# A change to a kernel

A Trainium2 kernel in raw Bass for eight cores. Each change is traced through the code before it is run; then its result is given, and at the end why.

## The inputs

From the reference program:

~~~python
D_MODEL = 1024
BATCH = 1
SEQ = 512
DEPTH = 1
N_ATTN_HEADS = 8
HEAD_DIM = 64
ATTN_WIDTH = N_ATTN_HEADS * HEAD_DIM
MOBA_BLOCK = 256
MOBA_TOPK = 3
MOBA_Q_BLOCK = 64
N_SGU_GROUPS = 8
SGU_GROUP_DIM = 64
SGU_WIDTH = N_SGU_GROUPS * SGU_GROUP_DIM
SGU_CHUNK = 128
D_FF = 2816
CONV_WIDTH = 3
N_MOD = 6
EPS = 1e-6
IN_WIDTH = 3 * ATTN_WIDTH + 2 * SGU_WIDTH + 2 * D_MODEL
kernel_name = 'hybrid_moba_gmlp_convffn_adaln'
_drawn_inputs = setup_inputs
def setup_inputs(seed: int = 0) -> dict:
    key = jax.random.key(seed)
    ks = jax.random.split(key, 18)
    def nrm(k, shape, scale):
        return jax.random.normal(k, shape, jnp.float32) * scale
    L = DEPTH
    return {
        'x': nrm(ks[0], (BATCH, SEQ, D_MODEL), 1.0),
        'c': nrm(ks[1], (BATCH, D_MODEL), 1.0),
        'w_mod': nrm(ks[2], (L, D_MODEL, N_MOD * D_MODEL), 0.5 * D_MODEL ** -0.5),
        'b_mod': nrm(ks[3], (L, N_MOD * D_MODEL), 0.02),
        'g_mix': 1.0 + nrm(ks[4], (L, D_MODEL), 0.05),
        'w_in': nrm(ks[5], (L, D_MODEL, IN_WIDTH), D_MODEL ** -0.5),
        'g_sgu': 1.0 + nrm(ks[6], (L, SGU_WIDTH), 0.05),
        'w_sgu_s': nrm(ks[7], (L, N_SGU_GROUPS, SGU_CHUNK, SGU_CHUNK), SGU_CHUNK ** -0.5),
        'b_sgu_s': 1.0 + nrm(ks[8], (L, N_SGU_GROUPS, SGU_CHUNK), 0.1),
        'w_attn_br': nrm(ks[9], (L, ATTN_WIDTH, D_MODEL), ATTN_WIDTH ** -0.5),
        'w_sgu_br': nrm(ks[10], (L, SGU_WIDTH, D_MODEL), SGU_WIDTH ** -0.5),
        'w_out': nrm(ks[11], (L, D_MODEL, D_MODEL), D_MODEL ** -0.5),
        'g_ffn': 1.0 + nrm(ks[12], (L, D_MODEL), 0.05),
        'w_up': nrm(ks[13], (L, D_MODEL, 2 * D_FF), D_MODEL ** -0.5),
        'w_conv': nrm(ks[14], (L, CONV_WIDTH, 2 * D_FF), CONV_WIDTH ** -0.5),
        'b_conv': nrm(ks[15], (L, 2 * D_FF), 0.02),
        'w_down': nrm(ks[16], (L, D_FF, D_MODEL), D_FF ** -0.5),
        'g_final': 1.0 + nrm(ks[17], (D_MODEL,), 0.05),
    }
def setup_inputs(seed=0):
    import zlib
    import numpy as np
    out = dict(_drawn_inputs(seed))
    spreads = {}
    factors = {'b_mod': 2.904,
     'g_mix': 6.102,
     'g_sgu': 8.0,
     'b_sgu_s': 5.113,
     'g_ffn': 4.069,
     'b_conv': 8.0}
    for name, (base, spread) in spreads.items():
        noise = np.random.default_rng([zlib.crc32(name.encode()), seed]).standard_normal(out[name].shape)
        drawn = base * np.exp(spread * noise) if base else spread * noise
        out[name] = jnp.asarray(drawn.astype(out[name].dtype))
    for name, factor in factors.items():
        out[name] = (out[name] * factor).astype(out[name].dtype)
    return out
~~~

## The kernel

This version passes the check below. Parts that the changes do not touch are left out, as marked.

~~~python
from contextlib import ExitStack
import concourse.bass as bass
from concourse import mybir
P = 128
CORES = 8
D_MODEL, SEQ, HEADS, HEAD_DIM = 1024, 512, 8, 64
WIDTH = HEADS * HEAD_DIM
GROUPS, CHUNK = 8, 128
D_FF = 2816
EPS = 1e-6
KC = D_MODEL // P
WC = WIDTH // P
FC = D_FF // P
TT = SEQ // P
OWN = SEQ // CORES
HALO = 2
ROWS = OWN + HALO
WINDOW = CHUNK + OWN
FIRST = WINDOW - ROWS
LATER = WINDOW - P
N = 512
MASKED = -3.0e38
TILE = 2 * N
BLOCKS = TILE // P
T_KV = 0
T_Q = T_KV + KC
T_VS = T_Q + WC
T_U = T_VS + KC // 2
T_GATES = T_U + WC
T_BRANCH = T_GATES + 2 * KC
T_OUT = T_BRANCH + 2 * KC // 2
T_UP = T_OUT + KC
UP_GROUPS = FC // 2
BEHIND = 2
UP_AT = [T_UP + 4 * g + 2 * max(0, g - BEHIND) for g in range(UP_GROUPS)]
DOWN_AT = [UP_AT[g + BEHIND] + 4 if g + BEHIND < UP_GROUPS else UP_AT[-1] + 6 + 2 * (g + BEHIND - UP_GROUPS)
           for g in range(UP_GROUPS)]
TILES = T_UP + 3 * FC
PAIR = 2
SLOTS = 16
UNDER_WAY = 5
SHIFT_M, SCALE_M, GATE_M, SHIFT_F, SCALE_F, GATE_F = (KC * n for n in range(6))
MODS = [at + k for k in range(KC) for at in (SCALE_M, SHIFT_M)]
MODS += [at + k for at in (GATE_M, SCALE_F, SHIFT_F, GATE_F) for k in range(KC)]
STREAM = []
late = iter(range(2 * KC, 6 * KC))
def more(*what, mods=0):
    STREAM.extend([*what, *(("mod", next(late)) for _ in range(mods))])
# ... lines 49 to 61 left out
PLACE = {what: n for n, what in enumerate(STREAM)}
UP_BANKS = (0, 1, 6, 7)
OUT_BANKS = (2, 3, 7)
DOWN_BANK, OWN_BANK, GATE_BANK, GAIN_BANK = 2, 3, 4, 5
LAST = 2
LAST_BANKS = (GATE_BANK, GAIN_BANK, 0)
PARTS = [slice(0, N // 2), slice(N // 2, 3 * N // 4), slice(3 * N // 4, N)]
HALVES = [slice(n * N // 2, (n + 1) * N // 2) for n in range(2)]
C_BMOD = 0
C_GMIX = C_BMOD + 6 * KC
C_GFFN = C_GMIX + KC
C_WCONV = C_GFFN + KC
C_BCONV = C_WCONV + 3 * 2 * FC
C_GSGU = C_BCONV + 2 * FC
C_GFINAL = C_GSGU + WC
C_KEEP = C_GFINAL + KC
C_ROW = C_KEEP + 1
N_COLS = C_ROW + 1
F32 = mybir.dt.float32
ALU = mybir.AluOpType
ACT = mybir.ActivationFunctionType
def decoder_slice(nc, xT, cols_in, c_in, stream, w_near, w_far, few_in, out):
    with ExitStack() as ctx:
        def sem(name):
            return ctx.enter_context(nc.semaphore(name))
        def sb(name, shape):
            return ctx.enter_context(nc.sbuf_tensor(name, shape, F32))
# ... lines 89 to 92 left out
        vs = sb("vs", [P, 2, WIDTH])
        vs_squares = sb("vs_squares", [P, 2, WIDTH])
        spatial = sb("spatial", [P, 2, GROUPS + 1, ROWS])
# ... lines 96 to 107 left out
        small = sb("small", [P, 24])
# ... lines 109 to 123 left out
        pair = sb("pair", [P, P])
        bank = [ctx.enter_context(nc.psum_tensor(f"bank{n}", [P, N], F32)) for n in range(8)]
        def square(k):
            return (kT, v)[k // WC][:, k % WC]
        def turned(b):
            return bank[b][:, :WC * ROWS].rearrange("p (c r) -> p c r", r=ROWS)
        def out_bank(c):
            return bank[OUT_BANKS[c % 3]][:, :ROWS]
        diagonal = kT.rearrange("p c (n q) -> p (c n) q", q=P)
        own_tok, gate_tok, gain_tok, final = (v[:, n] for n in range(4))
# ... lines 134 to 136 left out
        x_landed = [sem(f"x_landed{n}") for n in range(4)]
        sgu_landed = sem("sgu_landed")
        few_landed = sem("few_landed")
        few_spread = sem("few_spread")
# ... lines 141 to 150 left out
        c_spread = sem("c_spread")
        c_ready = sem("c_ready")
        own_saved = sem("own_saved")
        squared = sem("squared")
        summed_four = sem("summed_four")
        squares_summed = sem("squares_summed")
        root_ready = sem("root_ready")
        normed = sem("normed")
        mod_ready = sem("mod_ready")
        h_ready = sem("h_ready")
        kv_done = sem("kv_done")
        k_ready = sem("k_ready")
        v_ready = sem("v_ready")
        qT_ready = sem("qT_ready")
        vs_ready = sem("vs_ready")
        vs_mean_ready = sem("vs_mean_ready")
        vs_root_ready = sem("vs_root_ready")
        vs_normed = sem("vs_normed")
        spatial_masked = sem("spatial_masked")
        u_ready = sem("u_ready")
        spatial_done = sem("spatial_done")
        gated = sem("gated")
        scores_done = sem("scores_done")
        scores_masked = sem("scores_masked")
        exp_done = sem("exp_done")
        probs_ready = sem("probs_ready")
        probs_turned = sem("probs_turned")
        probsT_ready = sem("probsT_ready")
        heads_done = sem("heads_done")
        attn_ready = sem("attn_ready")
        gate_ready = sem("gate_ready")
# ... lines 182 to 193 left out
        down_in = sem("down_in")
        pair_built = sem("pair_built")
        diagonal_ready = sem("diagonal_ready")
        spread_done = sem("spread_done")
# ... lines 198 to 202 left out
        def wait_landed(engine, what):
            entry = PLACE[what] // PAIR
            engine.wait_ge(landed[entry % SLOTS], 16 * (entry // SLOTS + 1))
        def wait_tiles(engine, t):
            engine.wait_ge(tile_done, t)
        def lies_at(what):
            place = PLACE[what]
            return ring[:, place // PAIR % SLOTS, place % PAIR * TILE:(place % PAIR + 1) * TILE]
        def tile_at(t):
            return lies_at(("tile", t))
        block = ctx.enter_context(nc.Block())
        @block.sync
        def _(sp):
            def load_x(n):
                chunks = slice(n * KC // 4, (n + 1) * KC // 4)
                sp.dma_start(h[:, chunks], xT[n]).then_inc(x_landed[n], 16)
            def load(entry):
                if entry >= SLOTS:
                    for of, m in STREAM[(entry - SLOTS) * PAIR:(entry - SLOTS + 1) * PAIR]:
                        sp.wait_ge(mod_used if of == "mod" else tile_done, m + 1)
                if entry >= UNDER_WAY:
                    sp.wait_ge(landed[(entry - UNDER_WAY) % SLOTS], 16 * ((entry - UNDER_WAY) // SLOTS + 1))
                slot = entry % SLOTS
                if entry < len(STREAM) // PAIR - 1:
                    sp.dma_start(ring[:, slot], stream[:, entry]).then_inc(landed[slot], 16)
                else:
                    for n, part in enumerate((slice(0, TILE), *(slice(TILE + 2 * p.start, TILE + 2 * p.stop) for p in PARTS))):
                        sp.dma_start(ring[:, slot, part], stream[:, entry, part]).then_inc(last_landed[n], 16)
            sp.dma_start(c_act[:1], c_in).then_inc(c_landed, 16)
            for n in range(4):
                load_x(n)
            sp.dma_start(cols[:], cols_in).then_inc(cols_landed, 16)
            for entry in range(len(STREAM) // PAIR):
                if entry == PLACE["tile", T_Q] // PAIR:
                    sp.dma_start(spatial[:, 0], w_near).then_inc(sgu_landed, 16)
                    sp.dma_start(spatial[:LATER, 1], w_far).then_inc(sgu_landed, 16)
                    sp.dma_start(few[:], few_in).then_inc(few_landed, 16)
                load(entry)
            for n in range(2):
                sp.wait_ge(out_ready[n], 1)
                sp.dma_start(out[:, HALVES[n]], final[:, HALVES[n]]).then_inc(out_landed, 16)
            sp.wait_ge(out_landed, 32)
        @block.gpsimd
        def _(pool):
            pool.memset(eps[:], EPS).then_inc(consts_built, 1)
            pool.memset(ones[:], 1.0).then_inc(consts_built, 1)
            pool.wait_ge(consts_built, 2)
            pool.affine_select(out=ident[:], in_=ones[:], compare_op=ALU.is_equal, fill=0.0, base=0,
                               pattern=[[-1, P]], channel_multiplier=1).then_inc(consts_built, 1)
            for n in range(4):
                pool.wait_ge(x_landed[n], 16)
            pool.tensor_copy(own[:], h[:, :, FIRST:WINDOW]).then_inc(own_saved, 1)
            pool.wait_ge(consts_built, 3)
            for n, source in enumerate((ident, pair)):
                if n:
                    pool.wait_ge(pair_built, n)
                pool.affine_select(out=pair[:], in_=source[:], compare_op=ALU.not_equal, fill=1.0, base=OWN * (1 - 2 * n),
                                   pattern=[[-1, P]], channel_multiplier=1).then_inc(pair_built, 1)
            halves_at = dict(pattern=[[1, P]], fill=0.0, compare_op=ALU.is_ge)
            pool.affine_select(out=half_of[:], in_=ones[:2], base=0, channel_multiplier=-(P // 2), **halves_at).then_inc(half_built, 1)
# ... lines 263 to 266 left out
            pool.wait_ge(cols_landed, 16)
            for of, (source, at) in enumerate(((cols, C_GFINAL), (mod, GATE_F))):
                pool.wait_ge(mod_ready, KC + 2 + of)
                for c in range(KC):
                    pool.tensor_scalar(diagonal[:, of * KC + c], ident[:], source[:, at + c:at + c + 1], None, ALU.mult) \
                        .then_inc(diagonal_ready, 1)
        @block.scalar
        def _(act):
            for k in range(0, KC, 2):
                act.wait_ge(x_landed[k // 2], 16)
                act.activation(square(k), h[:, k], ACT.Square).then_inc(squared, 1)
                if k >= WC:
                    n = (k - WC) // 2
                    act.wait_ge(c_spread, n + 1)
                    act.activation(c_act[:, n * N:(n + 1) * N], bank[1 + n][:], ACT.Silu).then_inc(c_ready, 1)
            act.wait_ge(squares_summed, 1)
            act.wait_ge(consts_built, 1)
            act.activation(rstd[:], bank[0][:], ACT.Sqrt, scale=1.0 / D_MODEL, bias=eps[:]).then_inc(root_ready, 1)
            for k in range(KC):
                act.wait_ge(normed, k + 1)
                act.wait_ge(mod_ready, k + 1)
                act.activation(h[:, k], h[:, k], ACT.Identity, scale=gain[:, 0, k:k + 1],
                               bias=mod[:, SHIFT_M + k:SHIFT_M + k + 1]).then_inc(h_ready, 1)
            for c in range(WC):
                act.wait_ge(kv_done, c + 1)
                act.copy(kT[:, c], bank[c][:]).then_inc(k_ready, 1)
            act.wait_ge(few_spread, 2)
            act.copy(bias[:], turned(1)).then_inc(bias_saved, 1)
            wait_tiles(act, T_VS)
            act.activation(qT[:], turned(2), ACT.Copy, scale=HEAD_DIM ** -0.5).then_inc(qT_ready, 1)
            wait_tiles(act, T_U)
            act.activation(vs[:, 0], bank[4][:], ACT.Gelu_apprx_tanh).then_inc(vs_ready, 1)
            act.activation(vs[:LATER, 1], bank[5][:LATER], ACT.Gelu_apprx_tanh).then_inc(vs_ready, 1)
            wait_tiles(act, T_GATES)
            act.activation(u[:], turned(6), ACT.Gelu_apprx_tanh).then_inc(u_ready, 1)
            act.wait_ge(vs_mean_ready, 1)
            act.activation(small[:, 4:6], small[:, 2:4], ACT.Sqrt).then_inc(vs_root_ready, 1)
            for i in range(1 + WC):
                if i:
                    for e in range(2):
                        act.wait_ge(probs_turned, 2 * (i - 1) + e + 1)
                        if i > 1:
                            act.wait_ge(heads_done, i - 1)
                        act.copy(probsT[:, e], turned(2 + e)).then_inc(probsT_ready, 1)
                    wait_tiles(act, T_GATES + WC * i)
                    act.activation(gates[:, (i - 1) * WC:i * WC], turned(4 + (i - 1) % 2), ACT.Tanh, scale=0.5) \
                        .then_inc(gate_ready, 1)
                if i < WC:
                    for e in range(2):
                        act.wait_ge(scores_masked, 2 * i + e + 1)
                        act.activation(probs[:, e], probs[:, e], ACT.Exp, scale=-1.0, bias=small[:ROWS, 8 + e:9 + e],
                                       accum_out=small[:ROWS, 10 + e:11 + e]).then_inc(exp_done, 1)
            act.wait_ge(heads_done, WC)
            act.copy(attn[:], turned(7)).then_inc(attn_ready, 1)
            def load_root():
                act.activation(small[:1, 19:20], eps[:1], ACT.Sqrt)
            load_root()
            for c in range(KC):
                act.wait_ge(mixed_in, c + 1)
                act.activation(own_squares[:, c], own[:, c], ACT.Square).then_inc(own_squared, 1)
            act.wait_ge(own_summed, 1)
            act.activation(own_rstd[:, 0], bank[5][:, :ROWS], ACT.Sqrt, scale=1.0 / D_MODEL, bias=eps[:]) \
                .then_inc(own_root_ready, 1)
            act.wait_ge(own_scaled, 2)
# ... lines 331 to 334 left out
            def begin_conv(g):
                wait_tiles(act, UP_AT[g] + 4)
                if g >= 3:
                    act.wait_ge(glu_ready, g - 2)
                for j in range(4):
                    at = 2 * g + j % 2 + j // 2 * FC
                    act.activation(conv[:, g % 3, j], turned(UP_BANKS[g % 4])[:, j, HALO:], ACT.Identity,
                                   scale=cols[:, C_WCONV + 2 * 2 * FC + at:C_WCONV + 2 * 2 * FC + at + 1],
                                   bias=cols[:, C_BCONV + at:C_BCONV + at + 1]).then_inc(conv_begun, 1)
            def silu(g):
                act.wait_ge(conv_done, g + 1)
                act.activation(conv[:, g % 3, :2], conv[:, g % 3, :2], ACT.Silu).then_inc(silu_done, 1)
            for g in range(UP_GROUPS + 1):
# ... lines 348 to 353 left out
                for at, spread, to, b in ((5, KC, own_tok, OWN_BANK), (6, KC, gain_tok, GAIN_BANK), (9, 2 * KC, gate_tok, GATE_BANK)):
                    if g == at:
                        act.wait_ge(spread_done, spread)
                        act.copy(to, bank[b][:]).then_inc(spread_saved, 1)
            load_root()
            for n, part in enumerate(PARTS):
# ... lines 360 to 365 left out
            act.wait_ge(rstd_ready, 1)
            act.activation(final[:, HALVES[1]], scaled[:, HALVES[1]], ACT.Copy, scale=small[:, 15:16]).then_inc(out_ready[1], 1)
        @block.vector
        def _(dve):
            order = [0]
            def then(ins):
                order[0] += 1
                ins.then_inc(dve_order, 1)
                dve.wait_ge(dve_order, order[0])
            summed = [0]
            def sum_mods(count):
                for i in range(summed[0], summed[0] + count):
                    wait_landed(dve, ("mod", i))
                    w = lies_at(("mod", i))
                    dve.tensor_tensor_reduce(w, w, c_act[:], 1.0, 0.0, ALU.mult, ALU.add, mod_sum[:, MODS[i]:MODS[i] + 1]) \
                        .then_inc(mod_used, 1)
                summed[0] += count
            def add_bias(at, width):
                dve.wait_ge(mod_used, summed[0])
                return dve.tensor_tensor(mod[:, at:at + width], mod_sum[:, at:at + width],
                                         cols[:, C_BMOD + at:C_BMOD + at + width], ALU.add)
            def find_gain(n, at, g_at, k, width):
                return dve.scalar_tensor_tensor(out=gain[:, n, k:k + width], in0=mod[:, at + k:at + k + width], scalar=1.0,
                                                in1=cols[:, g_at + k:g_at + k + width], op0=ALU.add, op1=ALU.mult)
            def early_mod(k):
                sum_mods(2)
                add_bias(SHIFT_M + k, 1)
                then(add_bias(SCALE_M + k, 1))
                find_gain(0, SCALE_M, C_GMIX, k, 1).then_inc(mod_ready, 1)
            for pair in range(KC // 2):
                k = 2 * pair
                dve.wait_ge(x_landed[pair], 16)
                then(dve.tensor_tensor(square(k + 1), h[:, k + 1], h[:, k + 1], ALU.mult))
                dve.wait_ge(squared, pair + 1)
                ins = dve.tensor_tensor(square(k), square(k), square(k + 1), ALU.add)
                if pair % 2:
                    then(ins)
                    dve.tensor_tensor(square(k - 2), square(k - 2), square(k), ALU.add).then_inc(summed_four, 1)
            dve.wait_ge(c_ready, 2)
            dve.wait_ge(cols_landed, 16)
            early_mod(0)
            dve.wait_ge(root_ready, 1)
            then(dve.reciprocal(rstd[:], rstd[:]))
            dve.wait_ge(own_saved, 1)
            for k in range(KC):
                dve.tensor_tensor(h[:, k], h[:, k], rstd[:], ALU.mult).then_inc(normed, 1)
                if k + 1 < KC:
                    early_mod(k + 1)
            sum_mods(12)
            for n in range(TT):
                if n < TT - 1:
                    dve.wait_ge(kv_done, WC + n + 1)
                else:
                    wait_tiles(dve, T_Q)
                dve.tensor_copy(v[:, n], bank[4 + n][:]).then_inc(v_ready, 1)
            sum_mods(4)
            dve.wait_ge(few_spread, 1)
            dve.tensor_scalar(mask[:], bank[0][:ROWS], cols[:ROWS, C_ROW:C_ROW + 1], MASKED, ALU.is_gt, ALU.mult) \
                .then_inc(mask_built, 1)
            dve.wait_ge(sgu_landed, 16 * 2)
            for n, rows in enumerate((P, LATER)):
                weights, counts = spatial[:rows, n, :GROUPS], spatial[:rows, n, GROUPS:]
                dve.tensor_tensor(weights, weights, counts.broadcast_to([rows, GROUPS, ROWS]), ALU.mult).then_inc(spatial_masked, 1)
            dve.wait_ge(mask_built, 1)
            def find_vs_mean():
                then(dve.memset(small[:, 0:2], 1.0))
                for n, rows in enumerate((P, LATER)):
                    dve.wait_ge(vs_ready, n + 1)
                    then(dve.tensor_tensor_reduce(vs_squares[:rows, n], vs[:rows, n], vs[:rows, n], 1.0, 0.0,
                                                  ALU.mult, ALU.add, small[:rows, n:n + 1]))
                dve.tensor_scalar(small[:, 2:4], small[:, 0:2], 1.0 / WIDTH, EPS, ALU.mult, ALU.add) \
                    .then_inc(vs_mean_ready, 1)
            def norm_vs():
                dve.wait_ge(vs_root_ready, 1)
                then(dve.reciprocal(small[:, 6:8], small[:, 4:6]))
                for n, rows in enumerate((P, LATER)):
                    dve.tensor_scalar(vs[:rows, n], vs[:rows, n], small[:rows, 6 + n:7 + n], None, ALU.mult) \
                        .then_inc(vs_normed, 1)
            def mask_scores(i):
                for e in range(2):
                    n = 2 * i + e
                    dve.wait_ge(scores_done, n + 1)
                    if i:
                        dve.wait_ge(probs_turned, n - 1)
                    dve.tensor_tensor_reduce(probs[:, e], bank[e][:ROWS], mask[:], -1.0, -MASKED, ALU.add, ALU.min,
                                             small[:ROWS, 8 + e:9 + e]).then_inc(scores_masked, 1)
            def norm_probs(i):
                for e in range(2):
                    dve.wait_ge(exp_done, 2 * i + e + 1)
                    then(dve.reciprocal(small[:ROWS, 20 + e:21 + e], small[:ROWS, 10 + e:11 + e]))
                    dve.tensor_scalar(probs[:, e], probs[:, e], small[:ROWS, 20 + e:21 + e], None, ALU.mult) \
                        .then_inc(probs_ready, 1)
            find_vs_mean()
            norm_vs()
            for i in range(WC):
                mask_scores(i)
                norm_probs(i)
                sum_mods(2)
                if i == 1:
                    dve.wait_ge(spatial_done, 1)
                    dve.wait_ge(u_ready, 1)
                    for c in range(WC):
                        ins = dve.scalar_tensor_tensor(out=mixed[:, c], in0=turned(6)[:, c],
                                                       scalar=cols[:, C_GSGU + c:C_GSGU + c + 1], in1=bias[:, c],
                                                       op0=ALU.mult, op1=ALU.add)
                    then(ins)
                    dve.tensor_tensor(u[:], u[:], mixed[:], ALU.mult).then_inc(gated, 1)
            add_bias(SHIFT_F, KC).then_inc(mod_ready, 1)
            add_bias(GATE_M, KC)
            then(add_bias(SCALE_F, KC))
            find_gain(1, SCALE_F, C_GFFN, 0, KC).then_inc(mod_ready, 1)
            then(dve.tensor_scalar(mod[:, GATE_M:GATE_M + KC], mod[:, GATE_M:GATE_M + KC], 0.5, None, ALU.mult))
            dve.wait_ge(gate_ready, WC)
            for n in range(2):
                half = slice(n * WC, (n + 1) * WC)
                wait_tiles(dve, T_BRANCH + 2 * (n + 1))
                dve.scalar_tensor_tensor(out=merged[:, half], in0=gates[:, KC + n * WC:KC + (n + 1) * WC], scalar=1.0,
                                         in1=turned(n), op0=ALU.add, op1=ALU.mult)
            for n in range(2):
                half = slice(n * WC, (n + 1) * WC)
                wait_tiles(dve, T_BRANCH + KC // 2 + 2 * (n + 1))
                then(dve.scalar_tensor_tensor(out=gates[:, half], in0=gates[:, half], scalar=1.0, in1=turned((4, 6)[n]),
                                              op0=ALU.add, op1=ALU.mult))
                dve.tensor_tensor(merged[:, half], merged[:, half], gates[:, half], ALU.add).then_inc(merged_ready, 1)
            for c in range(KC):
                wait_tiles(dve, T_OUT + c + 1)
                dve.scalar_tensor_tensor(out=own[:, c], in0=out_bank(c), scalar=mod[:, GATE_M + c:GATE_M + c + 1], in1=own[:, c],
                                         op0=ALU.mult, op1=ALU.add).then_inc(mixed_in, 1)
            dve.wait_ge(own_root_ready, 1)
            then(dve.reciprocal(own_rstd[:], own_rstd[:]))
            dve.wait_ge(mixed_in, KC)
            for n in (1, 0):
                half = slice(n * WC, (n + 1) * WC)
                dve.tensor_tensor(h2[:, half], own[:, half], own_rstd[:].broadcast_to([P, WC, ROWS]), ALU.mult) \
                    .then_inc(own_scaled, 2 - n)
            dve.wait_ge(own_scaled, 3)
            for k in range(WC):
                ins = dve.tensor_scalar(h2[:, k], h2[:, k], gain[:, 1, k:k + 1], mod[:, SHIFT_F + k:SHIFT_F + k + 1],
                                        ALU.mult, ALU.add)
            then(ins)
            dve.tensor_scalar(h2[:, :WC, :HALO], h2[:, :WC, :HALO], cols[:, C_KEEP:C_KEEP + 1], None, ALU.mult) \
# ... lines 507 to 510 left out
            def add_taps(g):
                for tap in (1, 0):
                    if tap:
                        dve.wait_ge(conv_begun, 4 * (g + 1))
                    for j in range(4):
                        at = C_WCONV + tap * 2 * FC + 2 * g + j % 2 + j // 2 * FC
                        ins = dve.scalar_tensor_tensor(out=conv[:, g % 3, j], in0=turned(UP_BANKS[g % 4])[:, j, tap:tap + OWN],
                                                       scalar=cols[:, at:at + 1], in1=conv[:, g % 3, j],
                                                       op0=ALU.mult, op1=ALU.add)
                        if tap and j == 3:
                            then(ins)
                ins.then_inc(conv_done, 1)
            def gate_glu(g):
                dve.wait_ge(silu_done, g + 1)
                dve.tensor_tensor(glu[:, 2 * g:2 * g + 2], conv[:, g % 3, :2], conv[:, g % 3, 2:], ALU.mult) \
                    .then_inc(glu_ready, 1)
# ... lines 527 to 539 left out
            then(dve.tensor_tensor(final, bank[DOWN_BANK][:], gate_tok, ALU.mult))
            dve.tensor_tensor(own_tok, own_tok, final, ALU.add).then_inc(summed_but_last, 1)
            dve.wait_ge(summed_but_last, 1)
            for n, part in enumerate(PARTS):
                dve.wait_ge(last_done, n + 1)
                then(dve.tensor_tensor(final[:, part], bank[LAST_BANKS[n]][:, :part.stop - part.start], gate_tok[:, part], ALU.mult))
                dve.tensor_tensor(final[:, part], final[:, part], own_tok[:, part], ALU.add).then_inc(down_in, 1)
            for n, part in enumerate(PARTS):
                dve.wait_ge(down_in, n + 1)
                ins = dve.tensor_tensor(scaled[:, part], final[:, part], gain_tok[:, part], ALU.mult)
            then(ins)
            dve.wait_ge(own_root_ready, 2)
            dve.reciprocal(small[:, 15:16], small[:, 16:17]).then_inc(rstd_ready, 1)
            dve.wait_ge(rstd_ready, 1)
            dve.tensor_scalar(final[:, HALVES[0]], scaled[:, HALVES[0]], small[:, 15:16], None, ALU.mult).then_inc(out_ready[0], 1)
        @block.tensor
        def _(pe):
            def halves(to, w, moving, first, last):
                for e in range(2):
                    at = slice(P // 2 * e, P // 2 * (e + 1))
                    ins = pe.matmul(to[at], w[:, at], moving, start=first, stop=last)
                return ins
            def dense(to, t, first, blocks, moving):
                for b in range(blocks):
                    at = slice((first + b) * P, (first + b + 1) * P)
                    ins = halves(to, tile_at(t)[:, at], moving(b), b == 0, b == blocks - 1)
                return ins
            def own_h(k):
                return h[:, k, FIRST:WINDOW]
            def of(source):
                return lambda k: source[:, k]
            def turn(source, in_bank):
                for c in range(WC):
                    ins = pe.transpose(turned(in_bank)[:, c], source[:, c * P:(c + 1) * P], ident[:ROWS, :ROWS])
                return ins
            pe.wait_ge(consts_built, 2)
            pe.wait_ge(c_landed, 16)
            for n in range(2):
                pe.matmul(bank[1 + n][:], ones[:1], c_act[:1, n * N:(n + 1) * N], start=True, stop=True).then_inc(c_spread, 1)
            for n in range(2):
                pe.wait_ge(summed_four, n + 1)
                ins = pe.matmul(bank[0][:], ones[:], square(4 * n), start=n == 0, stop=n == 1)
            ins.then_inc(squares_summed, 1)
            pe.wait_ge(c_ready, 2)
            pe.wait_ge(root_ready, 1)
            for k in range(KC):
# ... lines 586 to 589 left out
                for c in range(WC):
                    ins = pe.matmul(bank[c][:], w[:, c * P:(c + 1) * P], h[:, k], start=k == 0, stop=k == KC - 1)
                    if k == KC - 1:
                        ins.then_inc(kv_done, 1)
                for n in range(TT):
                    ins = pe.matmul(bank[4 + n][:], h[:, k, n * P:(n + 1) * P], w[:, N:], start=k == 0, stop=k == KC - 1)
                    if k == KC - 1 and n < TT - 1:
                        ins.then_inc(kv_done, 1)
                ins.then_inc(tile_done, 1)
            pe.wait_ge(few_landed, 16)
            pe.wait_ge(k_ready, 2)
            pe.wait_ge(half_built, 2)
            pe.matmul(bank[0][:ROWS], ones[:1, :ROWS], few[:1, WC * ROWS:], start=True, stop=True).then_inc(few_spread, 1)
            pe.matmul(bank[1][:, :WC * ROWS], half_of[:], few[:, :WC * ROWS], start=True, stop=True).then_inc(few_spread, 1)
            pe.wait_ge(k_ready, 3)
            for c in range(WC):
                wait_landed(pe, ("tile", T_Q + c))
                dense(turned(2)[:, c], T_Q + c, 0, BLOCKS, own_h).then_inc(tile_done, 1)
            pe.wait_ge(v_ready, 2)
            for j in range(KC // 2):
                wait_landed(pe, ("tile", T_VS + j))
                for half in range(2):
                    k, w = 2 * j + half, tile_at(T_VS + j)[:, half * N:(half + 1) * N]
                    pe.matmul(bank[4][:], h[:, k, :P], w, start=k == 0, stop=k == KC - 1)
                    ins = pe.matmul(bank[5][:LATER], h[:, k, P:WINDOW], w, start=k == 0, stop=k == KC - 1)
                ins.then_inc(tile_done, 1)
            def score(p):
                for e in range(2):
                    rows = slice(64 * e, 64 * e + 64)
                    if p:
                        pe.wait_ge(scores_masked, 2 * p - 1 + e)
                    pe.matmul(bank[e][:ROWS], qT[rows, p], kT[rows, p], start=True, stop=True).then_inc(scores_done, 1)
            def turn_probs(p):
                for e in range(2):
                    n = 2 * p + e
                    pe.wait_ge(probs_ready, n + 1)
                    if p:
                        pe.wait_ge(probsT_ready, n - 1)
                    turn(probs[:, e], 2 + e).then_inc(probs_turned, 1)
            def weigh_values(p):
                pe.wait_ge(probsT_ready, 2 * p + 2)
                for e in range(2):
                    head = slice((2 * p + e) * HEAD_DIM, (2 * p + e + 1) * HEAD_DIM)
                    for n in range(TT):
                        ins = pe.matmul(turned(7)[64 * e:64 * e + 64, p], v[:, n, head], probsT[:, e, n],
                                        start=n == 0, stop=n == TT - 1)
                ins.then_inc(heads_done, 1)
            def mix_tokens():
                pe.wait_ge(vs_normed, 2)
                pe.wait_ge(spatial_masked, 2)
                pe.wait_ge(u_ready, 1)
                for g in range(GROUPS):
                    at = slice(g * HEAD_DIM, (g + 1) * HEAD_DIM)
                    to = turned(6)[64 * (g % 2):64 * (g % 2) + 64, g // 2]
                    pe.matmul(to, vs[:, 0, at], spatial[:, 0, g], start=True, stop=False)
                    ins = pe.matmul(to, vs[:LATER, 1, at], spatial[:LATER, 1, g], start=False, stop=True)
                ins.then_inc(spatial_done, 1)
            pe.wait_ge(k_ready, WC)
            pe.wait_ge(qT_ready, 1)
            pe.wait_ge(mask_built, 1)
            pe.wait_ge(bias_saved, 1)
            score(0)
            pe.wait_ge(v_ready, TT)
            for c in range(WC):
                wait_landed(pe, ("tile", T_U + c))
                dense(turned(6)[:, c], T_U + c, 0, BLOCKS, own_h).then_inc(tile_done, 1)
            pe.wait_ge(vs_ready, 2)
            pe.wait_ge(consts_built, 3)
            for i in range(WC):
                if i:
                    score(i)
                if i >= 2:
                    pe.wait_ge(gate_ready, i - 1)
                for j in range(WC):
                    t = T_GATES + i * WC + j
                    wait_landed(pe, ("tile", t))
                    dense(turned(4 + i % 2)[:, j], t, 0, BLOCKS, own_h).then_inc(tile_done, 1)
                    if i and j == 0:
                        turn_probs(i - 1)
                    if i and j == 2:
                        weigh_values(i - 1)
                    if i == 1 and j == 1:
                        mix_tokens()
            def branch(t, to, source):
                wait_landed(pe, ("tile", t))
                dense(to[:, t % 2 * 2], t, 0, WC, of(source))
                dense(to[:, t % 2 * 2 + 1], t, WC, WC, of(source)).then_inc(tile_done, 1)
            pe.wait_ge(scores_masked, 2 * WC)
            pe.wait_ge(gated, 1)
            for j in range(KC // 2):
                branch(T_BRANCH + j, turned(j // 2), u)
                if j == 0:
                    turn_probs(WC - 1)
# ... lines 683 to 688 left out
            def merged_part(k):
                pe.wait_ge(merged_ready, k // WC + 1)
                return merged[:, k]
# ... lines 692 to 696 left out
            for c in range(KC):
                pe.wait_ge(own_squared, c + 1)
                ins = pe.matmul(bank[5][:, :ROWS], ones[:], own_squares[:, c], start=c == 0, stop=c == KC - 1)
            ins.then_inc(own_summed, 1)
            def h2_part(k):
                pe.wait_ge(h2_ready, k // WC + 1)
                return h2[:, k]
            def by_tokens(b, c):
                return bank[b][c // WC * OWN:(c // WC + 1) * OWN, c % WC * P:(c % WC + 1) * P]
            def spread_own_and_gain(c):
                pe.wait_ge(diagonal_ready, c + 1)
                pe.matmul(by_tokens(OWN_BANK, c), own[:, c, HALO:], ident[:], start=True, stop=True)
                pe.matmul(by_tokens(GAIN_BANK, c), ones[:, :OWN], diagonal[:, c], start=True, stop=True).then_inc(spread_done, 1)
            def spread_gate(c):
                pe.wait_ge(diagonal_ready, KC + c + 1)
                pe.matmul(by_tokens(GATE_BANK, c), ones[:, :OWN], diagonal[:, KC + c], start=True, stop=True).then_inc(spread_done, 1)
            def down(g):
                pe.wait_ge(glu_ready, g + 1)
                for n in range(2):
                    f, t = 2 * g + n, DOWN_AT[g] + n
                    wait_landed(pe, ("tile", t))
                    for e in range(2):
                        ins = pe.matmul(bank[DOWN_BANK][OWN * e:OWN * (e + 1)], glu[:, f], tile_at(t)[:, e * N:(e + 1) * N],
                                        start=f == 0, stop=f == FC - 2 * LAST - 1)
                    ins.then_inc(tile_done, 1)
# ... lines 722 to 740 left out
            for f in range(FC - 2 * LAST, FC):
# ... lines 742 to 757 left out
                if t < TILES - 1:
                    ins.then_inc(tile_done, 1)
            pe.wait_ge(pair_built, 2)
            for n in range(len(PARTS)):
                pe.wait_ge(own_squared, KC + n + 1)
                ins = pe.matmul(bank[OWN_BANK][:, :1], pair[:], small[:, 12 + n:13 + n], start=n == 0, stop=n == len(PARTS) - 1)
            ins.then_inc(own_summed, 1)
def kernel(**inputs):
# ... lines 766 to 768 left out
    def a(name):
        return np.asarray(inputs[name])
    def columns(rows):
        return rows.reshape(-1, P).T
    def by_rows(w):
        k, n = w.shape
        return w.reshape(k // (2 * P), 2, P, n // N, N).transpose(3, 0, 2, 1, 4).reshape(-1, P, TILE)
    def by_outputs(w):
        k, n = w.shape
        blocks = w.reshape(k // P, P, n // P, P).transpose(2, 0, 1, 3).reshape(-1, BLOCKS, P, P)
        return blocks.transpose(0, 2, 1, 3).reshape(-1, P, TILE)
    w_in, w_up = a("w_in")[0], a("w_up")[0]
    q, k, v, u, vs = (w_in[:, n * WIDTH:(n + 1) * WIDTH] for n in range(5))
    up = np.stack([w_up[:, :D_FF].reshape(D_MODEL, UP_GROUPS, 2 * P), w_up[:, D_FF:].reshape(D_MODEL, UP_GROUPS, 2 * P)],
                  axis=2).reshape(D_MODEL, 2 * D_FF)
    tiles = np.concatenate([
        np.concatenate([k, v], axis=1).reshape(KC, P, TILE), by_outputs(q), by_rows(vs), by_outputs(u),
        by_outputs(w_in[:, 5 * WIDTH:]), by_outputs(a("w_sgu_br")[0]), by_outputs(a("w_attn_br")[0]),
        by_outputs(a("w_out")[0]), np.empty((3 * FC, P, TILE), np.float32)])
    for g in range(UP_GROUPS):
        tiles[UP_AT[g]:UP_AT[g] + 4] = by_outputs(up)[4 * g:4 * (g + 1)]
        tiles[DOWN_AT[g]:DOWN_AT[g] + 2] = a("w_down")[0].reshape(FC, P, TILE)[2 * g:2 * (g + 1)]
    last = tiles[DOWN_AT[-LAST]:].reshape(2 * LAST, P, 2, N)
    tiles[DOWN_AT[-LAST]:] = np.concatenate([last[..., part].reshape(2 * LAST, P, -1) for part in PARTS], axis=2)
    w_modT = a("w_mod")[0].T.reshape(6 * KC, P, D_MODEL)
    shared = {
        "c": a("c"),
        "stream": np.stack([w_modT[MODS[n]] if kind == "mod" else tiles[n] for kind, n in STREAM])
                    .reshape(-1, PAIR, P, TILE).transpose(2, 0, 1, 3).reshape(P, -1, PAIR * TILE),
    }
    per_channel = [columns(a(n).reshape(-1)) for n in ("b_mod", "g_mix", "g_ffn", "w_conv", "b_conv", "g_sgu", "g_final")]
    x, w_s, b_s = a("x")[0], a("w_sgu_s")[0], a("b_sgu_s")[0]
    maps = []
    for core in range(CORES):
        order = (np.arange(SEQ) + OWN * (core + 1) - WINDOW) % SEQ
        rows, window = order[FIRST:WINDOW], order[:WINDOW]
        causal = (window[:, None] // CHUNK == rows[None] // CHUNK) & (window[:, None] <= rows[None])
        keep = causal.astype(np.float32)
        w_window = np.concatenate([w_s[:, rows % CHUNK][:, :, window % CHUNK].transpose(2, 0, 1), keep[:, None]], axis=1)
        maps.append({
            "xT": x[order].T.reshape(4, KC // 4, P, SEQ).transpose(0, 2, 1, 3),
            "columns": np.concatenate([*per_channel, np.full((P, 1), core > 0, np.float32),
                                       np.resize(rows, (P, 1)).astype(np.float32)], axis=1),
            **shared,
            "w_near": w_window[:P], "w_far": w_window[P:],
            "few_in": np.concatenate([b_s[:, rows % CHUNK].reshape(WC, 2, ROWS).transpose(1, 0, 2).reshape(2, -1),
                                   np.stack([order, order])], axis=1).astype(np.float32),
        })
    names = ["xT", "columns", "c", "stream", "w_near", "w_far", "few_in"]
    shared = {name: np.ascontiguousarray(value) for name, value in shared.items()}
    maps = [{name: shared[name] if name in shared else np.ascontiguousarray(m[name]) for name in names} for m in maps]
    nc = bacc.Bacc("TRN2", target_bir_lowering=False, num_devices=CORES, dynamic_dma_scratch_size=1024)
    aps = [nc.dram_tensor(name, maps[0][name].shape, mybir.dt.from_np(maps[0][name].dtype), kind="ExternalInput").ap()
           for name in names]
    out = nc.dram_tensor("out", (P, N), F32, kind="ExternalOutput").ap()
    decoder_slice(nc, *aps, out)
    r = run_bass_kernel_spmd(nc, maps, core_ids=list(range(CORES)))
    return np.concatenate([r.results[n]["out"].reshape(2, OWN, N).transpose(1, 0, 2).reshape(OWN, D_MODEL) for n in range(CORES)])[None]
~~~

## The check

Each version is built for the chip and then run in the instruction-level simulator with its race detector on. The run must end, and the outputs must be finite and agree with the reference within bounds. A version can fail by a data race, a semaphore race, a deadlock, NaN or inf, wrong values, a read of memory that it has not written, or a refusal by the build. The simulator fills memory that was never written with NaN and refuses most reads of bytes that still belong to an earlier tile.

## Change 1, to the kernel above

~~~diff
--- before.py
+++ after.py
@@ -163,6 +163,8 @@
         v_ready = sem("v_ready")
         qT_ready = sem("qT_ready")
         vs_ready = sem("vs_ready")
+        vs_summed = sem("vs_summed")
+        vs_paired = sem("vs_paired")
         vs_mean_ready = sem("vs_mean_ready")
         vs_root_ready = sem("vs_root_ready")
         vs_normed = sem("vs_normed")
@@ -235,7 +237,7 @@
             for entry in range(len(STREAM) // PAIR):
                 if entry == PLACE["tile", T_Q] // PAIR:
                     sp.dma_start(spatial[:, 0], w_near).then_inc(sgu_landed, 16)
-                    sp.dma_start(spatial[:LATER, 1], w_far).then_inc(sgu_landed, 16)
+                    sp.dma_start(spatial[:, 1, :GROUPS // 2 + 1], w_far).then_inc(sgu_landed, 16)
                     sp.dma_start(few[:], few_in).then_inc(few_landed, 16)
                 load(entry)
             for n in range(2):
@@ -296,10 +298,10 @@
             act.activation(qT[:], turned(2), ACT.Copy, scale=HEAD_DIM ** -0.5).then_inc(qT_ready, 1)
             wait_tiles(act, T_U)
             act.activation(vs[:, 0], bank[4][:], ACT.Gelu_apprx_tanh).then_inc(vs_ready, 1)
-            act.activation(vs[:LATER, 1], bank[5][:LATER], ACT.Gelu_apprx_tanh).then_inc(vs_ready, 1)
+            act.activation(vs[:, 1, :WIDTH // 2], bank[5][:, :WIDTH // 2], ACT.Gelu_apprx_tanh).then_inc(vs_ready, 1)
             wait_tiles(act, T_GATES)
             act.activation(u[:], turned(6), ACT.Gelu_apprx_tanh).then_inc(u_ready, 1)
-            act.wait_ge(vs_mean_ready, 1)
+            act.wait_ge(vs_mean_ready, 2)
             act.activation(small[:, 4:6], small[:, 2:4], ACT.Sqrt).then_inc(vs_root_ready, 1)
             for i in range(1 + WC):
                 if i:
@@ -423,23 +425,25 @@
             dve.tensor_scalar(mask[:], bank[0][:ROWS], cols[:ROWS, C_ROW:C_ROW + 1], MASKED, ALU.is_gt, ALU.mult) \
                 .then_inc(mask_built, 1)
             dve.wait_ge(sgu_landed, 16 * 2)
-            for n, rows in enumerate((P, LATER)):
-                weights, counts = spatial[:rows, n, :GROUPS], spatial[:rows, n, GROUPS:]
-                dve.tensor_tensor(weights, weights, counts.broadcast_to([rows, GROUPS, ROWS]), ALU.mult).then_inc(spatial_masked, 1)
+            for n, groups in enumerate((GROUPS, GROUPS // 2)):
+                weights, counts = spatial[:, n, :groups], spatial[:, n, groups:groups + 1]
+                dve.tensor_tensor(weights, weights, counts.broadcast_to([P, groups, ROWS]), ALU.mult).then_inc(spatial_masked, 1)
             dve.wait_ge(mask_built, 1)
             def find_vs_mean():
-                then(dve.memset(small[:, 0:2], 1.0))
-                for n, rows in enumerate((P, LATER)):
+                for n, width in enumerate((WIDTH, WIDTH // 2)):
                     dve.wait_ge(vs_ready, n + 1)
-                    then(dve.tensor_tensor_reduce(vs_squares[:rows, n], vs[:rows, n], vs[:rows, n], 1.0, 0.0,
-                                                  ALU.mult, ALU.add, small[:rows, n:n + 1]))
-                dve.tensor_scalar(small[:, 2:4], small[:, 0:2], 1.0 / WIDTH, EPS, ALU.mult, ALU.add) \
-                    .then_inc(vs_mean_ready, 1)
+                    part = vs[:, n, :width]
+                    dve.tensor_tensor_reduce(vs_squares[:, n, :width], part, part, 1.0, 0.0, ALU.mult, ALU.add, small[:, n:n + 1]) \
+                        .then_inc(vs_summed, 1)
+                dve.wait_ge(vs_summed, 2)
+                dve.wait_ge(vs_paired, 1)
+                for n, total in enumerate((small[:, :1], bank[5][:, :1])):
+                    dve.tensor_scalar(small[:, 2 + n:3 + n], total, 1.0 / WIDTH, EPS, ALU.mult, ALU.add).then_inc(vs_mean_ready, 1)
             def norm_vs():
                 dve.wait_ge(vs_root_ready, 1)
                 then(dve.reciprocal(small[:, 6:8], small[:, 4:6]))
-                for n, rows in enumerate((P, LATER)):
-                    dve.tensor_scalar(vs[:rows, n], vs[:rows, n], small[:rows, 6 + n:7 + n], None, ALU.mult) \
+                for n, width in enumerate((WIDTH, WIDTH // 2)):
+                    dve.tensor_scalar(vs[:, n, :width], vs[:, n, :width], small[:, 6 + n:7 + n], None, ALU.mult) \
                         .then_inc(vs_normed, 1)
             def mask_scores(i):
                 for e in range(2):
@@ -611,7 +615,9 @@
                 for half in range(2):
                     k, w = 2 * j + half, tile_at(T_VS + j)[:, half * N:(half + 1) * N]
                     pe.matmul(bank[4][:], h[:, k, :P], w, start=k == 0, stop=k == KC - 1)
-                    ins = pe.matmul(bank[5][:LATER], h[:, k, P:WINDOW], w, start=k == 0, stop=k == KC - 1)
+                    for e in range(2):
+                        ins = pe.matmul(bank[5][LATER * e:LATER * (e + 1), :N // 2], h[:, k, P:WINDOW], w[:, e * N // 2:(e + 1) * N // 2],
+                                        start=k == 0, stop=k == KC - 1)
                 ins.then_inc(tile_done, 1)
             def score(p):
                 for e in range(2):
@@ -642,7 +648,9 @@
                     at = slice(g * HEAD_DIM, (g + 1) * HEAD_DIM)
                     to = turned(6)[64 * (g % 2):64 * (g % 2) + 64, g // 2]
                     pe.matmul(to, vs[:, 0, at], spatial[:, 0, g], start=True, stop=False)
-                    ins = pe.matmul(to, vs[:LATER, 1, at], spatial[:LATER, 1, g], start=False, stop=True)
+                    e, of_half = divmod(g, GROUPS // 2)
+                    ins = pe.matmul(to, vs[LATER * e:LATER * (e + 1), 1, of_half * HEAD_DIM:(of_half + 1) * HEAD_DIM],
+                                    spatial[LATER * e:LATER * (e + 1), 1, of_half], start=False, stop=True)
                 ins.then_inc(spatial_done, 1)
             pe.wait_ge(k_ready, WC)
             pe.wait_ge(qT_ready, 1)
@@ -660,10 +668,16 @@
                     score(i)
                 if i >= 2:
                     pe.wait_ge(gate_ready, i - 1)
+                if i == 1:
+                    pe.wait_ge(vs_mean_ready, 2)
                 for j in range(WC):
                     t = T_GATES + i * WC + j
                     wait_landed(pe, ("tile", t))
                     dense(turned(4 + i % 2)[:, j], t, 0, BLOCKS, own_h).then_inc(tile_done, 1)
+                    if not i and j == 2:
+                        pe.wait_ge(pair_built, 2)
+                        pe.wait_ge(vs_summed, 2)
+                        pe.matmul(bank[5][:, :1], pair[:], small[:, 1:2], start=True, stop=True).then_inc(vs_paired, 1)
                     if i and j == 0:
                         turn_probs(i - 1)
                     if i and j == 2:
@@ -810,7 +824,8 @@
             "columns": np.concatenate([*per_channel, np.full((P, 1), core > 0, np.float32),
                                        np.resize(rows, (P, 1)).astype(np.float32)], axis=1),
             **shared,
-            "w_near": w_window[:P], "w_far": w_window[P:],
+            "w_near": w_window[:P],
+            "w_far": np.concatenate([w_window[P:, [*range(n, n + GROUPS // 2), GROUPS]] for n in (0, GROUPS // 2)]),
             "few_in": np.concatenate([b_s[:, rows % CHUNK].reshape(WC, 2, ROWS).transpose(1, 0, 2).reshape(2, -1),
                                    np.stack([order, order])], axis=1).astype(np.float32),
         })
~~~

### Trace

1. The diff, hunk by hunk.
   - Semaphores `vs_summed` and `vs_paired` are added.
   - sp: `w_far` now goes to `spatial[:, 1, :5]` on 128 partitions.
   - act: the second Gelu reads `bank[5][:, :256]` and writes `vs[:, 1, :256]`. The root waits for `vs_mean_ready` 2.
   - dve: the mask multiply covers 8 groups, then 4, on all partitions. `find_vs_mean` loses its memset and its `then` calls, and uses `small[:, 0:4]` and `bank[5][:, :1]`. `norm_vs` covers widths 512 and 256.
   - pe: the far VS product is two column halves, on the two partition halves of bank 5. `mix_tokens` takes its far operands at partition 64e. A `pair` matmul into bank 5 and a wait before gate group 1 are added.
   - host: `w_far` becomes two stacks of five planes.

2. Constants: OWN 64, ROWS 66, WINDOW 192, LATER 64. `w_window` is [192, 9, 66]. `w_window[P:, [0,1,2,3,8]]` and `[4,5,6,7,8]` are each [64, 5, 66], stacked to [128, 5, 66]. The destination `spatial[:, 1, :5]` is [128, 5, 66], so the shapes match. Partition 64e+r holds groups 4e..4e+3 of far token r, and plane 4 is the mask. The two DMAs still give `sgu_landed` 32.

3. Does the mask multiply pick the right plane? For n=0, `groups:groups + 1` is plane 8; for n=1 it is plane 4. Both are loaded and the broadcast is [P, groups, 66]. Planes 5 to 8 of half 1 stay unwritten; the printed readers are `spatial[..., 1, of_half]` with of_half 0..3 and this multiply, so none reads them. Both inputs start at partition 0.

4. VS product, j=0, half=0: k=0, `start=True`. e=0 writes `bank[5][0:64, :256]` from `w[:, 0:256]`; e=1 writes `bank[5][64:128, :256]` from `w[:, 256:512]`. Does the second start clear the first group's bits? The Trainium skill's PSUM page says the clear covers the bank in the quadrants written: 0-1 for e=0 and 2-3 for e=1. The groups are disjoint. At k=7 both stop, and `tile_done` sits on the last matmul; matmuls complete in program order. The old bank 5 content was copied under `v_ready` 2, which pe has awaited.

5. The second Gelu waits for T_U = 16 tiles, so all VS tiles are complete, and every element of `bank[5][:, :256]` is written. `vs[:, 1, 256:]` is never written; the reduce and norm stop at 256, and mix uses `of_half * 64` up to 256. No NaN read there.

6. `find_vs_mean`: the old memset filled rows 64..127 of `small[:, 1]`. Who writes them now? The reduce for n=1 covers all 128 partitions, so both columns are complete. `vs_summed` gets 1 per reduce, both from dve, and the waits for 2 on dve and pe need both. The scratch output `vs_squares` is not read back. `small[:, 1:2]` is therefore ordered before the pair matmul.

7. Is `pair` the right matrix? The first select on `ident` fills 1 where 64 + p - q = 0; the second fills where -64 + p - q = 0. So pair has ones at q=p and q=p±64. Output q is s[q] + s[q±64], the sum over 512 channels for far token q mod 64, on both halves. pe awaits `pair_built` 2. Pool depends there only on early x loads and constants. Scaling by 1/WIDTH is correct for this total and for `small[:, :1]`.

8. Bank 5 around the pair matmul. It is issued at i=0 after j=2; gate group 0 uses bank 4. act's read of bank 5 has finished, since pe awaited `vs_ready` 2. dve awaits `vs_paired` 1 and reads `bank[5][:, :1]`. Can the i=1 tiles overwrite or collide with that read? `pe.wait_ge(vs_mean_ready, 2)` stands before the i=1 loop, and the second increment is on the very instruction reading bank 5. `score(1)` before it touches banks 0 and 1 only. No open accumulation group is in bank 5 at the matmul.

9. Does a cycle exist? pe at i=0, j=2 awaits `vs_summed` 2, which needs both Gelus, which need T_U tiles, already done. dve before that awaits masks and `sgu_landed`; `few_spread` was issued earlier. dve then awaits `vs_paired`, and pe issues it without needing `scores_masked`. act awaits T_GATES = 20 tiles for u, done before gate group 0, then mean 2. After the root, dve goes on to `mask_scores(0)`, which frees `score(1)`. No cycle.

10. Can the stream stall pe first? While dve is held, 16+12+4 = 32 mods are used. Tile 22 needs slots freed 16 entries (32 places) earlier. Part of STREAM's order is left out. At most 22 tiles plus the mods sit before tile 22, so the item to be freed is an early one, among the first mods for any interleaving near the consumption order. The later sums of 2 per i come behind it. The printed lines show no stall.

11. `norm_vs`: `small[:, 4:6]` is the root of fully written `small[:, 2:4]`, and act awaits 2 for both columns. The reciprocal is followed by `then`. `small[:, 7]` on partition q is far token q mod 64's factor, matching the layout in `vs`.

12. `mix_tokens`, g=0: e=0, of_half 0, operands on partitions 0..63. g=3: e=0, channels 192..255. g=4: e=1, of_half 0, partitions 64..127, channel 256 = group 4. g=7: of_half 3. The stationary operand is [64, 64], the moving one [64, 66], and both start at 64e, a legal row position. The result adds to the right 64 partitions.

13. Row tiles in one bank: the far matmul for g≥4 sits at row 64, and its near partner spans all 128 rows into the same elements of bank 6. The PSUM page names a collision between different row tiles of one tiling mode in one bank and quadrant. Near and far overlap in rows 64..127 and are not two row tiles of one mode. The far matmuls of g=2 (row 0) and g=4 (row 64) are of one mode and share quadrants 0-1, with two full-height matmuls between them, each needing the rows of its predecessors. g=3 and g=4 write different quadrants, again with a full-height matmul between. Matmuls start and complete in order, so the two far forms are not adjacent. How a checker treats this arrangement is the remaining doubt.

14. Accumulation bits in bank 6: each near matmul's `start=True` clears the bits of its two quadrants, then its far partner adds at once, before the next start there. Earlier groups are finished and keep their data.

15. Removed waits: the `then` calls around the memset and reduces are replaced by `vs_summed` 2. `norm_vs` writes `vs` after that wait, so the reads are complete. PE's read of `small[:, 1:2]` is finished under `vs_paired`.

16. Weighing: no fault follows from the printed lines. The riskiest new access is the pair sum in `bank[5][:, :1]`, closed by `pe.wait_ge(vs_mean_ready, 2)` before gate group 1. Next is the row-64 far matmul in bank 6, separated from the row-0 ones by full-height matmuls. The forecast is a pass, with a small chance of a bank conflict report.

Verdict before the run: it passes the check (chance of passing: 80 in 100).

### Result

The version failed with a data race.

~~~text
PsumBankConflict: PSUM bank conflict (core 0): PE WRITE(bank6) and the earlier PE WRITE(bank6) both use PSUM bank 6, partitions 0-31, and nothing orders them: the earlier instruction is PE instruction #337 and engine PE is only synchronized with PE instructions through #273. PSUM collision: two Tensor Engine matmuls from different row tiles (stationary operands at SBUF partitions 0 and 64, tiling mode 64x64) write the same PSUM bank quadrant (partitions 0-63 and 0-63) without ordering. The PE array runs different row tiles of one tiling mode concurrently; on trn2 this is NRT error 1004 (PSUM_COLLISION) at 4 or more fp32 columns per matmul and silently wrong sums at 1-2 columns.
Prior Instruction I-1530 :  PE Matmult out=[dt.float32@bank6_set+66:[[512, 64], [1, 66]]] in=[dt.float32@spatial_set+726:[[1188, 64], [1, 66]], dt.float32@vs_set+640:[[1024, 64], [1, 64]]] start_tensor_calc=False stop_tensor_calc=True tile_size=(64, 64) tile_position=(0, 0) 
Current Instruction I-1534 :  PE Matmult out=[dt.float32@bank6_set+132:[[512, 64], [1, 66]]] in=[dt.float32@spatial_set+76626:[[1188, 64], [1, 66]], dt.float32@vs_set+66048:[[1024, 64], [1, 64]]] start_tensor_calc=False stop_tensor_calc=True tile_size=(64, 64) tile_position=(64, 0) 
~~~

## Trying a fix

The message names two far matmuls of `mix_tokens`. The prior one writes `bank6_set+66` and reads `spatial_set+726` (594 + 2 * 66) at tile position (0, 0): g=2. The current one writes `bank6_set+132` and reads `spatial_set+76626` (64 * 1188 + 594) at (64, 0): g=4. Both write partitions 0-63 in mode 64x64. Their columns differ, but bank and quadrants are shared. The operands at `LATER * e` set this off. Step 13 met the pair and relied on queue order and the full-height matmuls between, which is not the ordering required between row tiles. The same slip joins g=0 to 4 and 6, and g=1 and 3 to 5 and 7. A repair must make PE wait for g=3's completion before g=4. One increment and one wait cover every pair and keep the stacked layout.

~~~diff
--- before.py
+++ after.py
@@ -166,4 +166,5 @@
         vs_summed = sem("vs_summed")
         vs_paired = sem("vs_paired")
+        first_half_mixed = sem("first_half_mixed")
         vs_mean_ready = sem("vs_mean_ready")
         vs_root_ready = sem("vs_root_ready")
@@ -648,8 +649,12 @@
                     at = slice(g * HEAD_DIM, (g + 1) * HEAD_DIM)
                     to = turned(6)[64 * (g % 2):64 * (g % 2) + 64, g // 2]
+                    if g == GROUPS // 2:
+                        pe.wait_ge(first_half_mixed, 1)
                     pe.matmul(to, vs[:, 0, at], spatial[:, 0, g], start=True, stop=False)
                     e, of_half = divmod(g, GROUPS // 2)
                     ins = pe.matmul(to, vs[LATER * e:LATER * (e + 1), 1, of_half * HEAD_DIM:(of_half + 1) * HEAD_DIM],
                                     spatial[LATER * e:LATER * (e + 1), 1, of_half], start=False, stop=True)
+                    if g == GROUPS // 2 - 1:
+                        ins.then_inc(first_half_mixed, 1)
                 ins.then_inc(spatial_done, 1)
             pe.wait_ge(k_ready, WC)
~~~

The far matmul of g=3 is the last at row 0, and matmuls complete in order, so its increment covers g=0 to 3 before any row-64 write. The wait needs only an earlier PE instruction, so it adds no cycle, and the semaphore has one increment and one wait. `spatial_done` keeps its count of 1. The failed run already reached g=4, past the pair sum. What remains is a fault in the later values or lines that the stop hid. Chance of passing: 90 in 100.

The patched version passed the check.

The pass confirms that one completion wait orders the two sets of far matmuls for the check; the patched version was not run on a chip. The patch cures the fault and keeps the stacked layout. The wait stands before g=4's near matmul, although only the far one needs it. That later place was not tried. The repair need not wait for g=3 before g=4, as was said before the run: g=4's far matmul shares quadrants only with g=0 and g=2, and g=3's completion is needed before g=5's far matmul. One wait for g=3 before g=4 covers both, and the pair g=2 and 6 too. The printed lines show no other place to mend.

## Why change 1 failed

The rule that decides is in both the message and the Trainium skill's PSUM page: different row tiles of one tiling mode may not write one bank and quadrant at the same time, and software must synchronize them. The former kernel read `vs[:LATER, 1, at]`, so every far matmul sat at row 0.

On a chip, unsynchronized row tiles raise error 1004 at 66 columns. Whether the full-height matmuls lying between g=2 and g=4 would prevent that is not measured; not run.

The trace in hindsight. Step 13 went wrong. It found the very pair, "the far matmuls of g=2 (row 0) and g=4 (row 64) are of one mode and share quadrants 0-1", then dismissed it "with two full-height matmuls between them, each needing the rows of its predecessors". That spacing was assumed to order the writes, while the PSUM page asks for synchronization by software and `mix_tokens` had no wait inside its g loop. The printed `score` was a hint: its row tiles 0 and 64 go to separate banks, `bank[e]`. "Matmuls start and complete in order" supports the repair's completion signal: it lets one increment on g=3 stand for g=0 to 3, but it does not replace the wait.

Step 16 repeats the error by calling the row-64 matmul "separated" and ranking the pair sum in bank 5 as riskier. Its "no fault follows from the printed lines" is false as well, since the printed `mix_tokens` alone shows the pair. The layout, pair sum and bank 5 ordering in steps 2 to 8 hold, and the patched version keeps them.

To carry over. When a change puts matmuls of one tiling mode at different row tiles, as here at partitions 0 and 64, list every output bank and quadrant that more than one of these row tiles writes, and require a completion wait or an explicit drain between those writes. Full-height matmuls issued in between do not count as that wait or drain.
